# A change to a kernel

A Trainium2 kernel in Tile for eight cores. Each change is traced through the code before it is run; then its result is given, and at the end why.

## The inputs

From the reference program:

~~~python
D_MODEL = 1024
BATCH = 1
SEQ = 2048
DEPTH = 2
N_MIXERS = 3
BLOCK = 128
NORM_EPS = 1e-6
SB_HEADS = 16
SB_HEAD_DIM = 64
SB_WIDTH = SB_HEADS * SB_HEAD_DIM
MLA_HEADS = 8
MLA_NOPE_DIM = 128
MLA_ROPE_DIM = 64
MLA_QK_DIM = MLA_NOPE_DIM + MLA_ROPE_DIM
MLA_V_DIM = 128
MLA_Q_RANK = 256
MLA_KV_RANK = 128
MLA_WIDTH = MLA_HEADS * MLA_V_DIM
ROPE_THETA = 10000.0
SWA_HEADS = 16
SWA_KV_HEADS = 4
SWA_GROUP = SWA_HEADS // SWA_KV_HEADS
SWA_HEAD_DIM = 64
SWA_WINDOW = 128
SWA_WIDTH = SWA_HEADS * SWA_HEAD_DIM
kernel_name = 'hybrid_sb_mla_swa_gated_trunk'
_drawn_inputs = setup_float32
def setup_float32(seed: int = 0) -> dict:
    key = jax.random.key(0)
    ks = jax.random.split(key, 24)
    sb_in = 4 * SB_WIDTH
    mla_in = MLA_Q_RANK + MLA_KV_RANK + MLA_ROPE_DIM + MLA_WIDTH
    swa_in = SWA_WIDTH + 2 * SWA_KV_HEADS * SWA_HEAD_DIM + SWA_WIDTH
    return {
        'x': jax.random.normal(ks[0], (BATCH, SEQ, D_MODEL), jnp.float32),
        'l0_norm': _gain(ks[1], D_MODEL),
        'l0_w_in': _dense(ks[2], D_MODEL, sb_in),
        'l0_w_out': _dense(ks[3], SB_WIDTH, D_MODEL),
        'l1_norm': _gain(ks[4], D_MODEL),
        'l1_w_in': _dense(ks[5], D_MODEL, mla_in),
        'l1_q_a_norm': _gain(ks[6], MLA_Q_RANK),
        'l1_w_uq': _dense(ks[7], MLA_Q_RANK, MLA_HEADS * MLA_QK_DIM),
        'l1_kv_a_norm': _gain(ks[8], MLA_KV_RANK),
        'l1_w_ukv': _dense(ks[9], MLA_KV_RANK, MLA_HEADS * (MLA_NOPE_DIM + MLA_V_DIM)),
        'l1_q_head_norm': _gain(ks[10], MLA_QK_DIM),
        'l1_k_head_norm': _gain(ks[11], MLA_QK_DIM),
        'l1_w_out': _dense(ks[12], MLA_WIDTH, D_MODEL),
        'l2_norm': _gain(ks[13], D_MODEL),
        'l2_w_in': _dense(ks[14], D_MODEL, swa_in),
        'l2_q_head_norm': _gain(ks[15], SWA_HEAD_DIM),
        'l2_k_head_norm': _gain(ks[16], SWA_HEAD_DIM),
        'l2_sinks': 0.5 * jax.random.normal(ks[17], (SWA_HEADS,), jnp.float32),
        'l2_w_out': _dense(ks[18], SWA_WIDTH, D_MODEL),
        'l3_norm': _gain(ks[19], D_MODEL),
        'l3_w_in': _dense(ks[20], D_MODEL, sb_in),
        'l3_w_out': _dense(ks[21], SB_WIDTH, D_MODEL),
    }
def setup_float32(seed=0):
    import zlib
    import numpy as np
    out = dict(_drawn_inputs(seed))
    spreads = {}
    factors = {'l0_norm': 4.636,
     'l1_norm': 8.0,
     'l1_q_a_norm': 8.0,
     'l1_kv_a_norm': 8.0,
     'l1_q_head_norm': 8.0,
     'l1_k_head_norm': 8.0}
    for name, (base, spread) in spreads.items():
        noise = np.random.default_rng([zlib.crc32(name.encode()), seed]).standard_normal(out[name].shape)
        drawn = base * np.exp(spread * noise) if base else spread * noise
        out[name] = __import__('jax').numpy.asarray(drawn.astype(out[name].dtype))
    for name, factor in factors.items():
        out[name] = (out[name] * factor).astype(out[name].dtype)
    return out
def setup_inputs():
    return {k: jnp.asarray(v).astype(jnp.bfloat16) for k, v in setup_float32(0).items()}
~~~

## The kernel

This version passes the check below. Parts that the changes do not touch are left out, as marked.

~~~python
import math
import numpy as np
import ml_dtypes
import concourse.bass as bass
from concourse import mybir
AF = mybir.ActivationFunctionType
OP = mybir.AluOpType
AX = mybir.AxisListType
BF = mybir.dt.bfloat16
F16 = mybir.dt.float16
F32 = mybir.dt.float32
I32 = mybir.dt.int32
GROUPS = [list(range(8))]
S = 2048
D = 1024
# ... lines 16 to 22 left out
class _Off:
    def __init__(self, t, lo):
        self.t, self.lo = t, lo
    def __getitem__(self, idx):
        a, b, c = idx
        return self.t[a, b, c.start - self.lo:c.stop - self.lo]
def _consts():
    ident = np.eye(128, dtype=np.float32)
# ... lines 31 to 33 left out
    ones = np.ones((128, 128), np.float32)
    sel = np.zeros((128, 128), np.float32)
    sel[:64] = 1.0
    fold = np.tile(np.eye(64, dtype=np.float32), (2, 2))
    c = np.concatenate([ident, tri, neg8, ones, sel, fold], axis=1)
    half = 32
    inv = (10000.0 ** (-np.arange(half, dtype=np.float32) / half)).astype(np.float32)
    ang = inv[:, None] * np.arange(S, dtype=np.float32)[None, :]
    cos, sin = np.cos(ang), np.sin(ang)
    cs = np.concatenate([cos, cos, -sin, sin], axis=0).astype(np.float32)
    causal = np.where(i[None, :] <= i[:, None], 0.0, -1.0e9).astype(np.float32)
    dif = np.eye(128, dtype=np.float32) - np.eye(128, k=-1, dtype=np.float32)
# ... lines 46 to 60 stand in the diff
    out = outs[0]
# ... lines 62 to 67 stand in the diff
         tc.sbuf_pool(name="act", bufs=1) as act, \
         tc.sbuf_pool(name="wk", bufs=2) as wk, \
# ... lines 70 to 91 stand in the diff
                in_=ins["l0_w_in"][:, bass.ds(pid * 128 + j * 1024, 128)].rearrange("(k p) f -> p k f", p=128))
        identf = cst.tile([128, 128], F32, name="identf")
        c64 = cst.tile([128, 1], F16, name="c64")
        nc.vector.memset(c64[:], 0.5)
        onesf = cst.tile([128, 128], F32, name="onesf")
        nc.gpsimd.memset(onesf[:], 1.0)
        def rstd(dst, ssq, dim, shape, extra=1.0):
            xs = wk.tile(shape, F32, name=f"nx{len(cnt)}", tag=f"nx{shape[1]}", bufs=1)
            t = wk.tile(shape, F32, name=f"nt{len(cnt)}", tag=f"nt{shape[1]}", bufs=1)
            cnt.append(0)
            nc.vector.tensor_scalar(xs[:], ssq, 1.0 / dim, EPS, OP.mult, OP.add)
            nc.vector.tensor_scalar(dst.bitcast(I32), xs[:].bitcast(I32), -0.5, 1597463007.0, OP.mult, OP.add)
            for it in range(2):
                nc.vector.scalar_tensor_tensor(t[:], dst, -0.5, dst, OP.mult, OP.mult)
# ... lines 106 to 111 stand in the diff
        for a in range(2):
            junk = lp.tile([128, D], BF, name=f"junk{a}", tag="L")
            nc.scalar.activation(junk[:], xn[a][:], AF.Square, accum_out=s0[:, a:a + 1])
# ... lines 115 to 129 stand in the diff
        sg = act.tile([128, S], F16, name="sg")
        v = act.tile([128, 16, 128], F16, name="v")
        dv = act.tile([128, 20, 128], F16, name="dv")
# ... lines 133 to 146 stand in the diff
            for n, (j, dst) in enumerate(((0, qT), (1, kT), (3, sg))):
                pp = pm.tile([128, 512], F32, name=f"pj{c}{j}", tag="mm")
                for k in range(8):
                    nc.tensor.matmul(pp[:], w0[:, k, j * 128:(j + 1) * 128], xT[:, :, k, :], start=(k == 0), stop=(k == 7))
                    if k == 3:
                        yield
                nc.vector.tensor_copy(dst[:, cs], pp[:])
                yield
            pv = pm.tile([128, 4, 128], F32, name=f"pv{c}", tag="mm")
            for t in range(4):
                for k in range(8):
                    for e in range(2):
                        nc.tensor.matmul(pv[e * 64:(e + 1) * 64, t, :], xT[:, t * 2 + e, k, :], w0[:, k, 256:384],
                                         start=(k == 0), stop=(k == 7), skip_group_check=True)
                if t == 1:
                    yield
            nc.vector.tensor_copy(v[:, c * 4:c * 4 + 4, :], pv[:])
            yield
            if c == 0:
                nc.gpsimd.memset(v0n[:], 0.0)
                nc.vector.tensor_scalar(v0n[0:1, :], v[0:1, 0, :], -1.0, None, OP.mult)
                pb = pm.tile([128, 128], F32, name="pb", tag="mm")
                nc.tensor.matmul(pb[:], ones, v0n[:], start=True, stop=True)
                nc.vector.tensor_copy(v0b[:], pb[:])
            lo = 4 * c - 1 if c else 0
            for part in range(2 if c else 1):
                if part:
                    pd = pm.tile([128, 128], F32, name=f"pd{c}1", tag="mm")
                    blocks = [4 * c - 1]
                else:
                    pd = pm.tile([128, 4, 128], F32, name=f"pd{c}0", tag="mm")
                    blocks = range(4 * c, 4 * c + 4)
                for b in blocks:
                    dst = pd[:] if part else pd[:, b - 4 * c, :]
                    end = b == 4 * c + 3
                    nc.tensor.matmul(dst, dif, v[:, b, :], start=True, stop=end)
                    if not end:
                        nc.tensor.matmul(dst, nxt, v[:, b + 1, :], start=False, stop=True)
                if part:
                    nc.vector.tensor_copy(dv[:, c * 5 - 1, :], pd[:])
                else:
                    nc.vector.tensor_copy(dv[:, c * 5:c * 5 + 4, :], pd[:])
# ... lines 189 to 194 stand in the diff
                lt = L[c, j]
                for tb in range(max(0, j - 4 * c), 4):
                    for h in range(2):
                        nc.tensor.matmul(C[:, j, tb, h:h + 1], lt[:, h, tb * 128:(tb + 1) * 128], ones[:, 0:1], start=True, stop=True)
            for j in range(4 * c + 3, -1, -1):
                lo = max(0, j - 4 * c) * 128
                ts = slice(c * 512 + lo, (c + 1) * 512)
                z = pz.tile([128, 2, 512], F32, name=f"za{c}_{j}", tag="z")
                for h in range(2):
# ... lines 204 to 210 stand in the diff
                if j >= 4 * c:
                    blk = lt[:, :, lo:lo + 128]
                    nc.gpsimd.affine_select(out=blk, in_=blk, pattern=[[0, 2], [1, 128]], compare_op=OP.is_gt, fill=0.0,
                                            base=0, channel_multiplier=-1)
                L[c, j] = lt
                if j + 2 <= 4 * c + 3:
                    colsum(j + 2)
# ... lines 218 to 224 stand in the diff
                nc.vector.tensor_tensor(cum[:, j + 1, lo:4, :], cum[:, j + 2, lo:4, :], C[:, j + 1, lo:4, :], OP.add)
# ... lines 226 to 240 stand in the diff
                o = po.tile([128, 4, 2, 64], F32, name=f"o{c}_{j}", tag="o")
                jc, ji = j // 4, j % 4
                slot = jc * 5 + (3 if i == 3 else 4 if ji == 3 else ji)
                for tb in range(lo, 4):
                    for h in range(2):
                        nc.tensor.matmul(o[:, tb, h, :], at[:, h, tb * 128:(tb + 1) * 128], dv[:, slot, h * 64:(h + 1) * 64],
                                         start=True, stop=True)
# ... lines 248 to 255 stand in the diff
                z = pz.tile([128, 2, 512], F32, name=f"zb{c}_{j}", tag="z")
                lt = L.pop((c, j))
                for h in range(2):
                    nc.tensor.matmul(z[:, h, lo:512], tri, lt[:, h, lo:512], start=True, stop=True)
                at = wk.tile([128, 2, 512], F16, name=f"at{c}_{j}", tag="at", bufs=3)
                nc.scalar.activation(at[:, :, lo:512], z[:, :, lo:512], AF.Exp)
                if i >= 0:
                    blk = at[:, :, lo:lo + 128]
                    nc.gpsimd.affine_select(out=blk, in_=blk, pattern=[[0, 2], [1, 128]], compare_op=OP.is_gt, fill=0.0,
                                            base=0, channel_multiplier=-1)
# ... lines 266 to 297 stand in the diff
        gqa = cst.tile([128, 2], BF, name="gqa")
        gkva = cst.tile([128, 1], BF, name="gkva")
        g1 = cst.tile([128, 8], BF, name="g1")
        gn = cst.tile([128, 1], F32, name="gn")
        K = {}
        def hold(dst, srct):
            nc.gpsimd.tensor_copy(dst, srct)
        def load_small():
            uq = ins["l1_w_uq"][:, :].rearrange("(k p) f -> p k f", p=128)
            nc.sync.dma_start(out=wq[:, :, 0:192], in_=uq)
            nc.sync.dma_start(out=wq[:, :, 192:224], in_=uq[:, :, 160:192])
# ... lines 309 to 328 left out
            nc.gpsimd.tensor_tensor(gn[:], K["gqn"][:], K["gkn"][:], OP.mult)
            for c in range(2):
                nc.gpsimd.tensor_scalar(csk[:, c, :], csk[:, c, :], K["gkr"][:, 0:1], None, OP.mult)
        def load_wo(dst, name):
            for q in range(4):
                nc.sync.dma_start(out=dst[:, 2 * q:2 * q + 2, :],
                                  in_=ins[name][256 * q:256 * q + 256, :].rearrange("(k p) f -> p k f", p=128))
        def load_w1():
            wi = ins["l1_w_in"][:, :].rearrange("(k p) f -> p k f", p=128)
            nc.sync.dma_start(out=w1[:, :, 0:448], in_=wi[:, :, 0:448])
            nc.sync.dma_start(out=w1[:, :, 448:480], in_=wi[:, :, 416:448])
# ... lines 340 to 357 stand in the diff
                pp = pm.tile([128, 4, 128], F32, name=f"op{C}{m2}", tag="mm")
                for m in range(4):
                    mm = m2 * 4 + m
                    nc.tensor.matmul(pp[:, m, :], xr[:, C, mm * 128:(mm + 1) * 128], ident, start=True, stop=False)
                    for k in range(8):
# ... lines 363 to 371 stand in the diff
            yield
            r1 = wk.tile([128, 128], F32, name=f"r1{C}", tag="r1", bufs=1)
            rstd(r1[:], ps[:], D, [128, 128])
            pay = wk.tile([128, 5, 128], F16, name=f"pay{C}", tag="pay", bufs=1)
            pl = pm.tile([128, 4, 128], F32, name=f"pl{C}", tag="mm")
            for m in range(4):
                for k in range(8):
# ... lines 379 to 388 stand in the diff
            nc.tensor.matmul(ps2[:, 1, :], ones, sq2[:, 2, :], start=True, stop=False)
            nc.tensor.matmul(ps2[:, 1, :], ones, sq2[:, 2, :], start=False, stop=True)
            nc.tensor.matmul(ps2[:, 2, :], sel, sq2[:, 3, :], start=True, stop=True)
            nc.vector.tensor_scalar(pay[:, 4, :], ps2[:, 2, :], 1.0 / 64, None, OP.mult)
            r2 = wk.tile([128, 256], F32, name=f"r2{C}", tag="r2", bufs=1)
            rstd(r2[:], ps2[:, 0:2, :].rearrange("p a b -> p (a b)"), 256, [128, 256])
            for m in range(2):
                nc.vector.scalar_tensor_tensor(pay[:, m, :], lat[:, m, :], gqa[:, m:m + 1], r2[:, 0:128], OP.mult, OP.mult)
            nc.vector.scalar_tensor_tensor(pay[:, 2, :], lat[:, 2, :], gkva[:, 0:1], r2[:, 128:256], OP.mult, OP.mult)
            kc = wk.tile([128, 128], F16, name=f"kc{C}", tag="kc", bufs=1)
            nc.vector.tensor_tensor(kc[:], lat[:, 3, :], csk[:, C, :], OP.mult)
            pk = pm.tile([128, 128], F32, name=f"pk{C}", tag="mm")
            nc.tensor.matmul(pk[:], fold, kc[:], start=True, stop=True)
# ... lines 402 to 418 stand in the diff
            gt = G[C]
# ... lines 420 to 438 stand in the diff
                s1 = wk.tile([128, 512], BF, name=f"s1{c}", tag="th")
                nc.scalar.activation(s1[:], pn[:], AF.Square)
                nc.vector.tensor_scalar(qn[:, cs], pn[:], gn[:, 0:1], None, OP.mult)
                pr = pm.tile([128, 512], F32, name=f"pr{c}", tag="mm")
                for k in range(2):
                    nc.tensor.matmul(pr[:], wq[:, k, 128:256], lat(k), start=(k == 0), stop=(k == 1))
                s2 = wk.tile([128, 512], BF, name=f"s2{c}", tag="sl")
                nc.scalar.activation(s2[:], pr[:], AF.Square)
                nc.vector.scalar_tensor_tensor(qr[:, cs], pr[:], K["gqr"][:, 0:1], csq[:], OP.mult, OP.mult)
                yield
                ps = pm.tile([128, 4], F32, name=f"psq{c}", tag="mm")
# ... lines 450 to 455 left out
                pk = pm.tile([128, 512], F32, name=f"pkn{c}", tag="mm")
                nc.tensor.matmul(pk[:], wkv[:, 0:128], lat(2), start=True, stop=True)
                s3 = wk.tile([128, 512], BF, name=f"s3{c}", tag="th")
                nc.scalar.activation(s3[:], pk[:], AF.Square)
                kt = wk.tile([128, 512], F32, name=f"kt{c}", tag="tmp", bufs=3)
                nc.vector.tensor_copy(kt[:], pk[:])
                ps2 = pm.tile([128, 4], F32, name=f"psk{c}", tag="mm")
# ... lines 463 to 468 left out
                prk = pm.tile([128, 512], F32, name=f"prk{c}", tag="mm")
                for t in range(4):
                    dgk = wk.tile([128, 128], F32, name=f"dgk{c}{t}", tag="dgk")
                    nc.vector.tensor_scalar(dgk[:], identf[:], rkc[:, t:t + 1], None, OP.mult)
                    nc.tensor.matmul(prk[:, t * 128:(t + 1) * 128], onesf[:], dgk[:], start=True, stop=True)
                nc.vector.tensor_tensor(kn[:, cs], kt[:], prk[:], OP.mult)
                nc.vector.tensor_tensor(kr[:, cs].rearrange("p (a b) -> p a b", a=4), lat(3),
                                        prk[:].rearrange("p (a b) -> p a b", a=4), OP.mult)
                yield
                pv = pm.tile([128, 4, 128], F32, name=f"pvm{c}", tag="mm")
                for t in range(4):
# ... lines 480 to 590 stand in the diff
~~~

## The check

Each version is built for the chip and then run in the instruction-level simulator with its race detector on. The run must end, and the outputs must be finite and agree with the reference within bounds. A version can fail by a data race, a semaphore race, a deadlock, NaN or inf, wrong values, a read of memory that it has not written, or a refusal by the build. The simulator fills memory that was never written with NaN and refuses most reads of bytes that still belong to an earlier tile. Tile gives a tile its slot at its first write; tiles of one tag take their slots in the order in which the code first writes them, while other ready work may be reordered; a deadlock over slots is found when the kernel is built. The race detector takes semaphore waits and drains, with what follows from them, as order. Queue order serves between TensorE's matmuls and transposes, except in the row-tile case below; on another engine it does not order a compute instruction's write after an earlier compute instruction's read, whatever the distance. It also counts as data races, when nothing orders them, two engines on one PSUM bank and 32-partition quadrant, reads included; two matmuls from different row tiles of one tiling mode into one bank and quadrant; and two Pool instructions in which different Q7 cores both read or both write the same 16 partitions, the cores being counted from each operand's start partition. A wait on an engine's compute instruction covers its earlier compute instructions. Most reads of SBUF or PSUM bytes last written under another tensor's name are refused, padding included.

## Change 1, to the kernel above

~~~diff
--- before.py
+++ after.py
@@ -46,15 +46,23 @@
     nxt = np.zeros((128, 128), np.float32)
     nxt[0, 127] = -1.0
     return np.concatenate([c, causal, dif, nxt], axis=1).astype(ml_dtypes.bfloat16), cs
-def _mix(main, filler, n):
-    for _ in main:
-        for _ in range(n):
-            if next(filler, StopIteration) is StopIteration:
-                break
-def _run(*gens):
-    for g in gens:
-        for _ in g:
-            pass
+class _Fill:
+    def __init__(self):
+        self.gens = []
+    def add(self, *gens):
+        self.gens.extend(gens)
+    def step(self, n=1):
+        while n and self.gens:
+            try:
+                next(self.gens[0])
+                n -= 1
+            except StopIteration:
+                self.gens.pop(0)
+    def drain(self):
+        self.step(10 ** 9)
+def _space(n):
+    for _ in range(n):
+        yield
 def kernel(tc, ins, outs):
     nc = tc.nc
     x = ins["x"]
@@ -62,6 +70,7 @@
     c_np, cs_np = _consts()
     c_dram = nc.inline_tensor(c_np)
     cs_dram = nc.inline_tensor(cs_np)
+    csh_dram = nc.inline_tensor(cs_np.astype(np.float16))
     pid = nc.sync.partition_id()
     with tc.sbuf_pool(name="cst", bufs=1) as cst, \
          tc.sbuf_pool(name="wp", bufs=1) as wp, \
@@ -70,22 +79,26 @@
          tc.sbuf_pool(name="lp", bufs=13) as lp, \
          tc.psum_pool(name="pz", bufs=2) as pz, \
          tc.psum_pool(name="pm", bufs=2) as pm, \
-         tc.psum_pool(name="po", bufs=2) as po:
+         tc.psum_pool(name="po", bufs=2) as po, \
+         tc.manual_schedule():
+        warm = cst.tile([128, 2], F32, name="warm")
+        nc.vector.memset(warm[:], 0.0)
+        nc.scalar.activation(warm[:, 0:1], warm[:, 1:2], AF.Softplus)
         xn = []
         for a in range(2):
             t = lp.tile([128, D], BF, name=f"xn{a}", tag="L")
             for b in range(2):
                 nc.sync.dma_start(out=t[b * 64:(b + 1) * 64, :], in_=x[0, bass.ds(pid * 64 + (2 * a + b) * 512, 64), :])
             xn.append(t)
-        gbc = wk.tile([128, D], BF, name="gbc", tag="lat", bufs=1)
-        nc.gpsimd.dma_start(gbc[:], ins["l0_norm"][:].partition_broadcast(128))
+        g0 = cst.tile([128, 8], BF, name="g0")
+        nc.sync.dma_start(g0[:], ins["l0_norm"][:].rearrange("(k p) -> p k", p=128))
         cb = cst.tile([128, 9 * 128], BF, name="cb")
         nc.sync.dma_start(cb[:], c_dram[:, :])
         ident, tri, ones, sel, fold = (cb[:, 0:128], cb[:, 128:256], cb[:, 384:512], cb[:, 512:640], cb[:, 640:768])
         causal = cb[:, 768:896]
         dif = cb[:, 896:1024]
         nxt = cb[:, 1024:1152]
-        w0 = wp.tile([128, 8, 512], BF, name="w0")
+        w0 = wp.tile([128, 8, 512], BF, name="w0", tag="w0")
         for j in (0, 1, 3, 2):
             nc.sync.dma_start(
                 out=w0[:, :, j * 128:(j + 1) * 128],
@@ -106,6 +119,14 @@
                 nc.vector.tensor_tensor(t[:], t[:], xs[:], OP.mult)
                 nc.vector.scalar_tensor_tensor(dst, t[:], 1.5, dst, OP.add, OP.mult)
         cnt = []
+        x01 = wp.tile([128, 2, 8, 8, 64], F16, name="x01", tag="x01")
+        x23 = wp.tile([128, 2, 8, 8, 64], F16, name="x23", tag="x23")
+        xc = [x01[:, 0], x01[:, 1], x23[:, 0], x23[:, 1]]
+        def gather_x(c):
+            with tc.collective(replica_groups=GROUPS, shared_outs=[xc[c]], sems=1) as cc:
+                (r,) = cc.sems
+                inc = cc.remote_dma_broadcast_einops(xc[c], xh[:, :, c * 64:(c + 1) * 64], remote_sem=r, repeat="R p k t -> S p R k t")
+                cc.wait_inc(r, inc, acquire=[xc[c]])
         xh = wk.tile([128, 8, 256], F16, name="xh", tag="sq1", bufs=1)
         s0 = wk.tile([128, 2], F32, name="s0", tag="s0", bufs=1)
         r0 = wk.tile([128, 2], F32, name="r0", tag="r0", bufs=1)
@@ -115,15 +136,16 @@
         for a in range(2):
             rstd(r0[:, a:a + 1], s0[:, a:a + 1], D, [128, 1])
             t = lp.tile([128, D], F16, name=f"xs{a}", tag="L")
-            nc.vector.scalar_tensor_tensor(t[:], xn[a][:], r0[:, a:a + 1], gbc[:], OP.mult, OP.mult)
+            nc.vector.tensor_scalar(t[:], xn[a][:], r0[:, a:a + 1], None, OP.mult)
             for q in range(2):
                 pp = pm.tile([128, 4, 128], F32, name=f"xt{a}{q}", tag="mm")
                 for k in range(4):
                     kk = q * 4 + k
                     nc.tensor.matmul(pp[:, k, :], t[:, kk * 128:(kk + 1) * 128], ident, start=True, stop=True)
-                eng = nc.scalar.copy if q else nc.vector.tensor_copy
-                eng(xh[:, q * 4:q * 4 + 4, a * 128:(a + 1) * 128], pp[:])
-        x1 = act.tile([128, 2, 8, 128], F16, name="x1")
+                qs = slice(q * 4, q * 4 + 4)
+                nc.vector.tensor_tensor(xh[:, qs, a * 128:(a + 1) * 128], pp[:], g0[:, qs].unsqueeze(2).to_broadcast([128, 4, 128]), OP.mult)
+            gather_x(2 * a)
+            gather_x(2 * a + 1)
         x1g = wk.tile([128, 8, 128], F16, name="x1g", bufs=1)
         qT = act.tile([128, S], F16, name="qT")
         kT = act.tile([128, S], F16, name="kT")
@@ -133,14 +155,6 @@
         v0n = act.tile([128, 128], F16, name="v0n")
         v0b = act.tile([128, 128], F32, name="v0b")
         og = act.tile([128, S], F16, name="og")
-        xc = {}
-        def gather_x(c):
-            dst = wp.tile([128, 8, 8, 64], F16, name=f"xc{c}", tag="xc", bufs=2)
-            with tc.collective(replica_groups=GROUPS, shared_outs=[dst[:]], sems=1) as cc:
-                (r,) = cc.sems
-                inc = cc.remote_dma_broadcast_einops(dst[:], xh[:, :, c * 64:(c + 1) * 64], remote_sem=r, repeat="R p k t -> S p R k t")
-                cc.wait_inc(r, inc, acquire=[dst[:]])
-            xc[c] = dst
         def proj0(c):
             cs = slice(c * 512, (c + 1) * 512)
             xT = xc[c]
@@ -189,6 +203,9 @@
             yield
         L = {}
         W = {}
+        A = {}
+        TH = {}
+        OA = {}
         def phase_a(c):
             C = po.tile([128, 16, 4, 2], F32, name=f"C{c}", tag="o")
             def colsum(j):
@@ -204,7 +221,7 @@
                     hp = slice(h * 64, h * 64 + 64)
                     nc.tensor.matmul(z[:, h, lo:512], kT[hp, j * 128:(j + 1) * 128], qT[hp, ts], start=True, stop=True)
                 if lo:
-                    lt = _Off(lp.tile([128, 2, 512 - lo], F16, name=f"L{c}_{j}", tag=f"L{lo}", bufs=1), lo)
+                    lt = _Off(lp.tile([128, 2, 512 - lo], F16, name=f"L{c}_{j}", tag=f"L{lo}", bufs=2), lo)
                 else:
                     lt = lp.tile([128, 2, 512], F16, name=f"L{c}_{j}", tag="L")
                 nc.scalar.activation(lt[:, :, lo:512], z[:, :, lo:512], AF.Softplus, scale=0.125)
@@ -218,7 +235,7 @@
                 yield
             colsum(1)
             colsum(0)
-            cum = wk.tile([128, 17, 4, 2], F32, name=f"cum{c}", tag="cum", bufs=1)
+            cum = wk.tile([128, 17, 4, 2], F32, name=f"cum{c}", tag="cum", bufs=2)
             nc.gpsimd.memset(cum[:, 0:4 * c + 5], 0.0)
             for j in range(4 * c + 2, -2, -1):
                 lo = max(0, j + 1 - 4 * c)
@@ -226,15 +243,16 @@
             W[c] = cum
             yield
         def phase_b(c):
-            cs = slice(c * 512, (c + 1) * 512)
-            w = wk.tile([128, 17, 4, 2], F32, name=f"w{c}", tag="w", bufs=1)
-            acc = wk.tile([128, 4, 2, 64], F32, name=f"acc{c}", tag="acc", bufs=1)
+            w = wk.tile([128, 17, 4, 2], F32, name=f"w{c}", tag="w", bufs=2)
+            acc = [wk.tile([128, 4, 2, 64], F32, name=f"acc{c}{e}", tag=f"acc{e}", bufs=1) for e in range(2)]
+            A[c] = acc
             pend = []
             def setup():
+                nc.gpsimd.memset(acc[1][:], 0.0)
                 nc.scalar.activation(w[:, 0:4 * c + 5], W[c][:, 0:4 * c + 5], AF.Exp, scale=-1.0)
-                nc.vector.tensor_tensor(acc[:], v0b[:].rearrange("p (h d) -> p h d", h=2).unsqueeze(1).to_broadcast([128, 4, 2, 64]),
+                nc.vector.tensor_tensor(acc[0][:], v0b[:].rearrange("p (h d) -> p h d", h=2).unsqueeze(1).to_broadcast([128, 4, 2, 64]),
                                         w[:, 0].unsqueeze(3).to_broadcast([128, 4, 2, 64]), OP.mult)
-                nc.vector.tensor_tensor(acc[:], acc[:], v[:, 4 * c:4 * c + 4, :].rearrange("p t (h d) -> p t h d", h=2), OP.add)
+                nc.vector.tensor_tensor(acc[0][:], acc[0][:], v[:, 4 * c:4 * c + 4, :].rearrange("p t (h d) -> p t h d", h=2), OP.add)
             def av(j, at):
                 i = j - 4 * c
                 lo = max(0, i)
@@ -248,8 +266,8 @@
                 tmp = wk.tile([128, 4, 2, 64], F32, name=f"tm{c}_{j}", tag="tmp", bufs=3)
                 nc.vector.tensor_tensor(tmp[:, lo:4], o[:, lo:4], w[:, j + 1, lo:4, :].unsqueeze(3).to_broadcast([128, 4 - lo, 2, 64]),
                                         OP.mult)
-                eng = nc.vector if j % 3 == 2 else nc.gpsimd
-                eng.tensor_tensor(acc[:, lo:4], acc[:, lo:4], tmp[:, lo:4], OP.add)
+                e = 0 if j % 3 == 2 or j == 0 else 1
+                (nc.vector, nc.gpsimd)[e].tensor_tensor(acc[e][:, lo:4], acc[e][:, lo:4], tmp[:, lo:4], OP.add)
             for j in range(4 * c + 3, -1, -1):
                 i = j - 4 * c
                 lo = max(0, i) * 128
@@ -266,32 +284,44 @@
                 if j == 4 * c + 3:
                     setup()
                 pend.append((j, at))
-                if len(pend) > 1:
+                if len(pend) > 2:
                     av(*pend.pop(0))
                 yield
             av(*pend.pop(0))
             th = wk.tile([128, 512], F16, name=f"th{c}", tag="th")
-            nc.scalar.activation(th[:], sg[:, cs], AF.Tanh, scale=0.5)
+            nc.scalar.activation(th[:], sg[:, c * 512:(c + 1) * 512], AF.Tanh, scale=0.5)
+            TH[c] = th
+            yield
+            av(*pend.pop(0))
+        def finish_b(c):
+            cs = slice(c * 512, (c + 1) * 512)
+            acc = A[c]
             sl = wk.tile([128, 512], F16, name=f"sl{c}", tag="sl")
-            nc.vector.scalar_tensor_tensor(sl[:], th[:], 1.0, sg[:, cs], OP.add, OP.mult)
-            ah = wk.tile([128, 4, 128], F16, name=f"ah{c}", tag="ah", bufs=1)
-            nc.vector.tensor_copy(ah[:], acc[:].rearrange("p t h d -> p t (h d)"))
-            ot = po.tile([128, 4, 128], F32, name=f"ot{c}", tag="o")
+            nc.vector.scalar_tensor_tensor(sl[:], TH[c][:], 1.0, sg[:, cs], OP.add, OP.mult)
+            yield
+            ah = wk.tile([128, 4, 128], F16, name=f"ah{c}", tag="ah", bufs=2)
+            nc.vector.tensor_tensor(ah[:], acc[0][:].rearrange("p t h d -> p t (h d)"), acc[1][:].rearrange("p t h d -> p t (h d)"), OP.add)
+            yield
+            ot = pm.tile([128, 4, 128], F32, name=f"ot{c}", tag="mm")
             for t in range(4):
                 nc.tensor.matmul(ot[:, t, :], ah[:, t, :], ident, start=True, stop=True)
             nc.vector.scalar_tensor_tensor(og[:, cs], ot[:].rearrange("p t f -> p (t f)"), 0.5, sl[:], OP.mult, OP.mult)
-            yield
-        def exchange(name, src, dt=F16, rearrange=None, repeat=None, shape=None, bufs=1):
-            dst = wp.tile(shape, dt, name=name, tag="xc", bufs=2) if name[:2] in ("ya", "la") else \
-                act.tile(shape, dt, name=name, tag="x" + {"ob": "oa"}.get(name[:2], name[:2]), bufs=bufs)
-            with tc.collective(replica_groups=GROUPS, shared_outs=[dst[:]], sems=1) as cc:
+            if c % 2:
+                C = c // 2
+                OA[C] = exchange(f"oa{C}", og[:, C * 1024:(C + 1) * 1024].rearrange("p (s f) -> p s f", s=8),
+                                 rearrange="R p S f -> S p R f", shape=[128, 8, 128])
+            yield
+        def exchange(name, src, dt=F16, rearrange=None, repeat=None, shape=None, dst=None, tag=None, bufs=1):
+            if dst is None:
+                dst = wp.tile(shape, dt, name=name, tag=tag or "x" + name[:2], bufs=bufs)[:]
+            with tc.collective(replica_groups=GROUPS, shared_outs=[dst], sems=1) as cc:
                 (r,) = cc.sems
-                inc = cc.remote_dma_broadcast_einops(dst[:], src, remote_sem=r, rearrange=rearrange, repeat=repeat)
-                cc.wait_inc(r, inc, acquire=[dst[:]])
+                inc = cc.remote_dma_broadcast_einops(dst, src, remote_sem=r, rearrange=rearrange, repeat=repeat)
+                cc.wait_inc(r, inc, acquire=[dst])
             return dst
         wq = wp.tile([128, 2, 256], BF, name="wq")
         wkv = wp.tile([128, 256], BF, name="wkv")
-        w1 = wp.tile([128, 8, 1536], BF, name="w1")
+        w1 = wp.tile([128, 8, 1536], BF, name="w1", tag="w1")
         xr = act.tile([128, 2, D], BF, name="xr")
         wo0 = wp.tile([128, 8, D], BF, name="wo0", tag="wo")
         csk = cst.tile([128, 2, 128], F32, name="csk")
@@ -340,18 +370,19 @@
             nc.sync.dma_start(out=w1[:, :, 480:512], in_=wi[:, :, 384:416])
             for q in range(4):
                 nc.sync.dma_start(out=w1[:, :, 512 + 256 * q:768 + 256 * q], in_=wi[:, :, 448 + 256 * q:704 + 256 * q])
-        qn = act.tile([128, S], F16, name="qn")
-        qr = act.tile([128, S], F16, name="qr")
-        kn = act.tile([128, S], F16, name="kn")
-        kr = act.tile([128, S], F16, name="kr")
-        vm = act.tile([128, 16, 128], F16, name="vm")
         gm = og
         X = {}
         G = {}
+        def late_tiles():
+            nonlocal x1, vm, qn, qr, kn, kr
+            t = wp.tile([128, 4096], F16, name="late", tag="w0")
+            x1 = t[:, 0:2048].rearrange("p (c m t) -> p c m t", c=2, m=8)
+            vm = t[:, 2048:4096].rearrange("p (b f) -> p b f", b=16)
+            t = wp.tile([128, 4, 2048], F16, name="qk", tag="x23")
+            qn, qr, kn, kr = (t[:, i] for i in range(4))
+        x1 = vm = qn = qr = kn = kr = None
         def mla_in(C):
-            oa = exchange(f"oa{C}", og[:, C * 1024:(C + 1) * 1024].rearrange("p (s f) -> p s f", s=8),
-                          rearrange="R p S f -> S p R f", shape=[128, 8, 128])
-            yield
+            oa = OA[C]
             sq = wk.tile([128, 8, 128], BF, name=f"sq1{C}", tag="sq1", bufs=1)
             for m2 in range(2):
                 ms = slice(m2 * 4, m2 * 4 + 4)
@@ -363,9 +394,12 @@
                         nc.tensor.matmul(pp[:, m, :], wo0[:, k, mm * 128:(mm + 1) * 128], oa[:, k, :], start=False, stop=(k == 7))
                     if m % 2:
                         yield
-                nc.vector.tensor_copy(x1[:, C, ms, :], pp[:])
-                nc.gpsimd.tensor_tensor(x1g[:, ms], x1[:, C, ms], g1[:, ms].unsqueeze(2).to_broadcast([128, 4, 128]), OP.mult)
-                nc.vector.tensor_tensor(sq[:, ms], x1[:, C, ms], x1[:, C, ms], OP.mult)
+                (nc.scalar.copy if C else nc.vector.tensor_copy)(x1[:, C, ms, :], pp[:])
+                nc.vector.tensor_tensor(x1g[:, ms], pp[:], g1[:, ms].unsqueeze(2).to_broadcast([128, 4, 128]), OP.mult)
+                if C:
+                    nc.scalar.activation(sq[:, ms], pp[:], AF.Square)
+                else:
+                    nc.gpsimd.tensor_tensor(sq[:, ms], x1[:, C, ms], x1[:, C, ms], OP.mult)
             ps = pm.tile([128, 128], F32, name=f"ssq1{C}", tag="mm")
             for k in range(8):
                 nc.tensor.matmul(ps[:], ones, sq[:, k, :], start=(k == 0), stop=(k == 7))
@@ -379,10 +413,22 @@
                     nc.tensor.matmul(pl[:, m, :], w1[:, k, m * 128:(m + 1) * 128], x1g[:, k, :], start=(k == 0), stop=(k == 7))
                 if m % 2:
                     yield
+            gt = wk.tile([128, 8, 128], F16, name=f"gt{C}", tag="sq1", bufs=1)
+            def gates(m2):
+                pg = pm.tile([128, 4, 128], F32, name=f"pg{C}{m2}", tag="mm")
+                for m in range(4):
+                    mm = m2 * 4 + m
+                    for k in range(8):
+                        nc.tensor.matmul(pg[:, m, :], w1[:, k, 512 + mm * 128:512 + (mm + 1) * 128], x1g[:, k, :],
+                                         start=(k == 0), stop=(k == 7))
+                    if m % 2:
+                        yield
+                nc.vector.tensor_tensor(gt[:, m2 * 4:m2 * 4 + 4, :], pg[:], r1[:].unsqueeze(1).to_broadcast([128, 4, 128]), OP.mult)
             lat = wk.tile([128, 4, 128], F32, name=f"lat{C}", tag="lat", bufs=1)
             nc.vector.tensor_tensor(lat[:], pl[:], r1[:].unsqueeze(1).to_broadcast([128, 4, 128]), OP.mult)
             sq2 = wk.tile([128, 4, 128], BF, name=f"sq2{C}", tag="sq2", bufs=1)
             nc.vector.tensor_tensor(sq2[:], lat[:], lat[:], OP.mult)
+            yield from gates(0)
             ps2 = pm.tile([128, 3, 128], F32, name=f"ssq2{C}", tag="mm")
             nc.tensor.matmul(ps2[:, 0, :], ones, sq2[:, 0, :], start=True, stop=False)
             nc.tensor.matmul(ps2[:, 0, :], ones, sq2[:, 1, :], start=False, stop=True)
@@ -402,17 +448,7 @@
             nc.vector.tensor_copy(pay[:, 3, :], pk[:])
             X[C] = exchange(f"la{C}", pay[:], repeat="R p f t -> S p R f t", shape=[128, 8, 5, 128])
             yield
-            gt = wk.tile([128, 8, 128], F16, name=f"gt{C}", tag="sq1", bufs=1)
-            for m2 in range(2):
-                pg = pm.tile([128, 4, 128], F32, name=f"pg{C}{m2}", tag="mm")
-                for m in range(4):
-                    mm = m2 * 4 + m
-                    for k in range(8):
-                        nc.tensor.matmul(pg[:, m, :], w1[:, k, 512 + mm * 128:512 + (mm + 1) * 128], x1g[:, k, :],
-                                         start=(k == 0), stop=(k == 7))
-                    if m % 2:
-                        yield
-                nc.vector.tensor_tensor(gt[:, m2 * 4:m2 * 4 + 4, :], pg[:], r1[:].unsqueeze(1).to_broadcast([128, 4, 128]), OP.mult)
+            yield from gates(1)
             G[C] = gt
             yield
         def mla_gate(C):
@@ -420,19 +456,23 @@
             tt = wk.tile([128, 8, 128], F16, name=f"tt{C}", tag="lat", bufs=1)
             nc.scalar.activation(tt[:], gt[:], AF.Tanh, scale=0.5)
             nc.vector.scalar_tensor_tensor(gt[:], tt[:], 1.0, gt[:], OP.add, OP.mult)
-            G[C] = exchange(f"ga{C}", gt[:], rearrange="R p S f -> S p R f", shape=[128, 8, 128])
+            G[C] = exchange(f"ga{C}", gt[:], rearrange="R p S f -> S p R f", shape=[128, 8, 128], bufs=2)
         sc = 1.0 / math.sqrt(192.0)
         rqc = act.tile([128, 16], F32, name="rqc")
         def mla_up(C):
             la = X[C]
+            cq = []
+            for n in range(2):
+                t = wk.tile([128, 512], F16, name=f"csq{C}{n}", tag="csq", bufs=2)
+                nc.sync.dma_start(t[:], csh_dram[:, (2 * C + n) * 512:(2 * C + n + 1) * 512])
+                cq.append(t)
             for n in range(2):
                 rs = slice(n * 4, n * 4 + 4)
                 c = C * 2 + n
                 cs = slice(c * 512, (c + 1) * 512)
                 def lat(f):
                     return la[:, rs, f, :]
-                csq = wk.tile([128, 512], F32, name=f"csq{c}", tag="csq", bufs=1)
-                nc.sync.dma_start(csq[:], cs_dram[:, cs])
+                csq = cq[n]
                 pn = pm.tile([128, 512], F32, name=f"pn{c}", tag="mm")
                 for k in range(2):
                     nc.tensor.matmul(pn[:], wq[:, k, 0:128], lat(k), start=(k == 0), stop=(k == 1))
@@ -480,111 +520,158 @@
                     nc.tensor.matmul(pv[:, t, :], la[:, n * 4 + t, 2, :], wkv[:, 128:256], start=True, stop=True)
                 nc.vector.tensor_copy(vm[:, c * 4:c * 4 + 4, :], pv[:])
                 yield
-        def mla_attn(tb):
-            ga = G[tb // 8]
+        P = {}
+        def attn_s(tb, u):
             n = (tb + 1) * 128
             ts = slice(tb * 128, (tb + 1) * 128)
-            nt = (n + 1023) // 1024
-            zs = []
-            mx = wk.tile([128, 2], F32, name=f"mx{tb}", tag="mx")
-            for u in range(nt):
-                w = min(1024, n - u * 1024)
+            w = min(1024, n - u * 1024)
+            if u == 0:
+                P[tb] = (wk.tile([128, 2], F32, name=f"nm{tb}", tag="nm", bufs=3), wk.tile([128, 2], F32, name=f"sm{tb}", tag="sm", bufs=3), [])
+            nm, sm, p = P[tb]
+            if n <= 512:
+                z = pm.tile([128, 512], F32, name=f"s{tb}_{u}", tag="mm")
+            else:
                 z = pz.tile([128, 1024], F32, name=f"s{tb}_{u}", tag="z")
-                for b in range(0, w, 512):
-                    e = min(512, w - b)
-                    ks = slice(u * 1024 + b, u * 1024 + b + e)
-                    last = u * 1024 + b + e == n
-                    nc.tensor.matmul(z[:, b:b + e], qn[:, ts], kn[:, ks], start=True, stop=False)
-                    nc.tensor.matmul(z[:, b:b + e], qr[:, ts], kr[:, ks], start=False, stop=not last)
-                    if last:
-                        nc.tensor.matmul(z[:, b + e - 128:b + e], ident, causal, start=False, stop=True)
-                nc.vector.reduce_max(mx[:, u:u + 1], z[:, 0:w], axis=AX.X)
-                zs.append((z, w))
-            nm = wk.tile([128, 1], F32, name=f"nm{tb}", tag="nm")
+            for b in range(0, w, 512):
+                e = min(512, w - b)
+                ks = slice(u * 1024 + b, u * 1024 + b + e)
+                last = u * 1024 + b + e == n
+                nc.tensor.matmul(z[:, b:b + e], qn[:, ts], kn[:, ks], start=True, stop=False)
+                nc.tensor.matmul(z[:, b:b + e], qr[:, ts], kr[:, ks], start=False, stop=not last)
+                if last:
+                    nc.tensor.matmul(z[:, b + e - 128:b + e], ident, causal, start=False, stop=True)
+            mx = wk.tile([128, 1], F32, name=f"mx{tb}{u}", tag="mx")
+            nc.vector.reduce_max(mx[:], z[:, 0:w], axis=AX.X)
+            nc.vector.tensor_scalar(nm[:, u:u + 1], mx[:], rqc[:, tb:tb + 1], -1.0, OP.mult, OP.mult)
+            pu = lp.tile([128, 1024], F16, name=f"p{tb}_{u}", tag="L")
+            p.append(pu)
+            nc.scalar.activation(pu[:, 0:w], z[:, 0:w], AF.Exp, bias=nm[:, u:u + 1], scale=rqc[:, tb:tb + 1],
+                                 accum_out=sm[:, u:u + 1])
+        def attn_n(tb):
+            nm, sm, p = P[tb]
+            nt = len(p)
+            rs = wk.tile([128, 2], F32, name=f"rs{tb}", tag="rs")
+            dg = [wk.tile([128, 128], F16, name=f"dg{tb}{u}", tag="dg", bufs=4) for u in range(nt)]
             if nt == 2:
-                nc.vector.tensor_tensor(mx[:, 0:1], mx[:, 0:1], mx[:, 1:2], OP.max)
-            nc.vector.tensor_scalar(nm[:], mx[:, 0:1], rqc[:, tb:tb + 1], -1.0, OP.mult, OP.mult)
-            p = [lp.tile([128, 1024], F16, name=f"p{tb}_{u}", tag="L") for u in range(nt)]
-            sm = wk.tile([128, 2], F32, name=f"sm{tb}", tag="sm")
-            for u, (z, w) in enumerate(zs):
-                nc.scalar.activation(p[u][:, 0:w], z[:, 0:w], AF.Exp, bias=nm[:, 0:1], scale=rqc[:, tb:tb + 1],
-                                     accum_out=sm[:, u:u + 1])
-            rs = wk.tile([128, 1], F32, name=f"rs{tb}", tag="rs")
-            if nt == 2:
-                nc.vector.tensor_tensor(rs[:], sm[:, 0:1], sm[:, 1:2], OP.add)
-                nc.vector.reciprocal(rs[:], rs[:])
+                nt_ = wk.tile([128, 1], F32, name=f"nn{tb}", tag="nn")
+                f = wk.tile([128, 2], F32, name=f"f{tb}", tag="f")
+                nc.vector.tensor_tensor(nt_[:], nm[:, 0:1], nm[:, 1:2], OP.min)
+                nc.scalar.activation(f[:], nm[:], AF.Exp, bias=nt_[:, 0:1], scale=-1.0)
+                nc.vector.tensor_tensor(sm[:], sm[:], f[:], OP.mult)
+                nc.vector.tensor_tensor(rs[:, 0:1], sm[:, 0:1], sm[:, 1:2], OP.add)
+                nc.vector.reciprocal(rs[:, 0:1], rs[:, 0:1])
+                for u in range(2):
+                    nc.vector.tensor_scalar(dg[u][:], ident, f[:, u:u + 1], rs[:, 0:1], OP.mult, OP.mult)
             else:
-                nc.vector.reciprocal(rs[:], sm[:, 0:1])
-            dg = wk.tile([128, 128], F16, name=f"dg{tb}", tag="dg")
-            nc.vector.tensor_scalar(dg[:], ident, rs[:, 0:1], None, OP.mult)
+                nc.vector.reciprocal(rs[:, 0:1], sm[:, 0:1])
+                nc.vector.tensor_scalar(dg[0][:], ident, rs[:, 0:1], None, OP.mult)
+            P[tb] = (p, dg)
+        def attn_av(tb):
+            p, dg = P.pop(tb)
+            nt = len(p)
+            ga = G[tb // 8]
+            ts = slice(tb * 128, (tb + 1) * 128)
             pt = [lp.tile([128, 8, 128], F16, name=f"pt{tb}_{u}", tag="L") for u in range(nt)]
             nb = tb + 1
+            o = po.tile([128, 128], F32, name=f"om{tb}", tag="o")
+            def av(b0):
+                for b in range(b0, min(nb, b0 + 4)):
+                    nc.tensor.matmul(o[:], vm[:, b, :], pt[b // 8][:, b % 8, :], start=(b == 0), stop=(b == nb - 1))
             for b0 in range(0, nb, 4):
                 b1 = min(nb, b0 + 4)
                 pp = pm.tile([128, 4, 128], F32, name=f"tp{tb}_{b0}", tag="mm")
                 for b in range(b0, b1):
-                    nc.tensor.matmul(pp[:, b - b0, :], p[b // 8][:, (b % 8) * 128:(b % 8 + 1) * 128], dg[:], start=True, stop=True)
-                eng = nc.scalar.copy if (b0 // 4) % 2 else nc.vector.tensor_copy
+                    nc.tensor.matmul(pp[:, b - b0, :], p[b // 8][:, (b % 8) * 128:(b % 8 + 1) * 128], dg[b // 8][:], start=True, stop=True)
+                eng = nc.vector.tensor_copy if (b0 // 4) % 3 == 0 else nc.scalar.copy
                 eng(pt[b0 // 8][:, b0 % 8:b0 % 8 + b1 - b0, :], pp[:, 0:b1 - b0, :])
-            o = po.tile([128, 128], F32, name=f"om{tb}", tag="o")
-            for b in range(nb):
-                nc.tensor.matmul(o[:], vm[:, b, :], pt[b // 8][:, b % 8, :], start=(b == 0), stop=(b == nb - 1))
+                if b0:
+                    av(b0 - 4)
+                if b0 % 8 == 4:
+                    yield
+            av((nb - 1) // 4 * 4)
             nc.vector.scalar_tensor_tensor(gm[:, ts], o[:], 0.5, ga[:, tb % 8, :], OP.mult, OP.mult)
+            yield
+        def attn(tbs):
+            prev = None
+            for tb in tbs:
+                for u in range(tb // 8 + 1):
+                    attn_s(tb, u)
+                    yield
+                if prev is not None:
+                    yield from attn_av(prev)
+                attn_n(tb)
+                prev = tb
+            yield from attn_av(prev)
         def mla_out(C):
             oa = exchange(f"ob{C}", gm[:, C * 1024:(C + 1) * 1024].rearrange("p (s f) -> p s f", s=8),
-                          rearrange="R p S f -> S p R f", shape=[128, 8, 128])
+                          rearrange="R p S f -> S p R f", shape=[128, 8, 128], tag="xoa")
+            yield
+            yb = wp.tile([128, 2, 8, 512], BF, name=f"yb{C}", tag=("wo", "w1")[C])
             for n in range(2):
                 pp = pm.tile([128, 512], F32, name=f"fo{C}{n}", tag="mm")
+                for m in range(4):
+                    nc.tensor.matmul(pp[:, m * 128:(m + 1) * 128], x1[:, C, n * 4 + m, :], ident, start=(m == 0), stop=False)
                 for k in range(8):
-                    nc.tensor.matmul(pp[:], oa[:, k, :], wo1[:, k, n * 512:(n + 1) * 512], start=(k == 0), stop=False)
-                for m in range(4):
-                    nc.tensor.matmul(pp[:, m * 128:(m + 1) * 128], x1[:, C, n * 4 + m, :], ident, start=False, stop=(m == 3))
-                y = wk.tile([128, 512], BF, name=f"y{C}{n}", tag="y", bufs=1)
+                    nc.tensor.matmul(pp[:], oa[:, k, :], wo1[:, k, n * 512:(n + 1) * 512], start=False, stop=(k == 7))
+                    if k == 3:
+                        yield
+                y = wk.tile([128, 512], BF, name=f"y{C}{n}", tag="ah", bufs=2)
                 nc.vector.tensor_copy(y[:], pp[:])
-                ya = exchange(f"ya{C}{n}", y[:], dt=BF, repeat="R p f -> S p R f", shape=[128, 8, 512], bufs=2)
+                ya = exchange(f"ya{C}{n}", y[:], dt=BF, repeat="R p f -> S p R f", dst=yb[:, n])
                 nc.sync.dma_start(out=out[0, C * 1024:(C + 1) * 1024, n * 512:(n + 1) * 512].rearrange("(r p) f -> p r f", p=128),
-                                  in_=ya[:])
+                                  in_=ya)
+                yield
         id_dram = nc.inline_tensor(np.eye(128, dtype=np.float32))
-        gather_x(0)
-        gather_x(1)
-        _run(proj0(0))
-        gather_x(2)
-        f = proj0(1)
-        _mix(phase_a(0), f, 2)
-        _run(f)
-        hold(wq[0:1, 0, 0:1], qT[0:1, 512:513])
-        hold(xr[0:1, :, 0:1], qT[0:1, 512:514].unsqueeze(2))
+        F = _Fill()
+        def main(gen, n):
+            for _ in gen:
+                F.step(n)
+        F.add(proj0(0))
+        F.drain()
+        hold(wq[0:1, 0, 0:1], x23[0:1, 1, 0, 0, 0:1])
+        hold(xr[0:1, :, 0:1], x23[0:1, 1, 0, 0, 0:2].unsqueeze(2))
         load_small()
-        gather_x(3)
-        _run(phase_b(0))
-        hold(wo0[0:1, :, 0:1], kT[0:1, 512:520].unsqueeze(2))
+        hold(wo0[0:1, :, 0:1], x23[0:1, 1, 0, 0, 0:8].unsqueeze(2))
         load_wo(wo0, "l0_w_out")
-        f = proj0(2)
-        _mix(phase_a(1), f, 2)
-        _run(f)
-        hold(w1[0:1, 0, 0:1536:256], kT[0:1, 512:518])
+        hold(w1[0:1, 0, 0:1536:256], x23[0:1, 1, 0, 0, 0:6])
         load_w1()
-        _run(phase_b(1))
-        f = proj0(3)
-        m0 = mla_in(0)
-        next(m0)
-        _mix(phase_a(2), f, 1)
-        _run(f)
-        _run(phase_b(2))
-        _mix(phase_a(3), m0, 1)
-        _run(m0)
+        F.add(proj0(1))
+        main(phase_a(0), 2)
+        F.drain()
+        wo1 = wp.tile([128, 8, D], BF, name="wo1", tag="x01")
+        load_wo(wo1, "l1_w_out")
+        F.add(proj0(2))
+        main(phase_a(1), 1)
+        F.drain()
+        main(phase_b(0), 0)
+        F.add(finish_b(0), proj0(3))
+        main(phase_b(1), 1)
+        F.drain()
+        late_tiles()
+        F.add(finish_b(1), _space(5))
+        main(phase_a(2), 1)
+        F.drain()
+        F.add(mla_in(0))
+        main(phase_b(2), 1)
+        F.drain()
         mla_gate(0)
-        f = mla_up(0)
-        _mix(phase_b(3), f, 1)
-        _run(f)
-        _run(mla_in(1))
+        F.add(finish_b(2), _space(3), mla_up(0))
+        main(phase_a(3), 1)
+        F.drain()
+        F.add(attn(range(4)))
+        main(phase_b(3), 1)
+        F.drain()
+        F.add(finish_b(3))
+        F.drain()
+        F.add(attn(range(4, 8)))
+        F.step(6)
+        m1 = mla_in(1)
+        main(m1, 0)
         mla_gate(1)
-        wo1 = wp.tile([128, 8, D], BF, name="wo1", tag="wo")
-        load_wo(wo1, "l1_w_out")
-        for tb in range(8):
-            mla_attn(tb)
-        _run(mla_up(1))
-        mla_out(0)
-        for tb in range(8, 16):
-            mla_attn(tb)
-        mla_out(1)
+        F.drain()
+        F.add(mla_out(0))
+        main(mla_up(1), 1)
+        F.add(attn(range(8, 16)))
+        F.drain()
+        F.add(mla_out(1))
+        F.drain()
~~~

### Trace

1. The hunks in order.
 - `_mix`/`_run` give way to `_Fill` and `_space`.
 - `csh_dram` is added as an fp16 copy of the cos/sin table.
 - `tc.manual_schedule()` joins the `with`, and a `warm` Softplus is added.
 - `gbc` becomes `g0` [128,8], applied when PSUM is emptied into `xh`.
 - `x01` and `x23` (16384 bytes per partition each) replace the per-chunk `xc` tiles. All four gathers move to the front.
 - The `L{lo}` tags, `cum` and `w` go to 2 buffers. `acc` splits into `acc0` and `acc1`, each `bufs=1`.
 - The tail of `phase_b` moves to `finish_b`, which holds the `oa` exchange. `ot` moves to tag "mm".
 - `late_tiles` reuses tags "w0" and "x23". `wo1` reuses "x01", and `yb` reuses "wo" and "w1".
 - `mla_in` computes its gates in two halves. `mla_up` loads `csq` in fp16.
 - `mla_attn` becomes `attn_s`/`attn_n`/`attn_av`, with a maximum per 1024-column chunk.
 - The driver at the bottom is rewritten.

2. Weight-slot reuse. Does a new tenant come before a reader of the old one? `x01` is read by `proj0(0)` and `proj0(1)`, and both are drained before `load_wo(wo1, ...)`. `w0` and `x23` are last read in `proj0(3)`, drained before `late_tiles()`. The `hold` copies from `x23` are earlier still. `wo0` and `w1` are last read in `mla_in(1)`, which ends before `mla_out(0)` takes "wo" and `mla_out(1)` takes "w1". Sizes agree: `late` is 8192 bytes like `w0`, `qk` 16384 like `x23`, and `yb` 16384 against 16384 and 24576. Closed by the drains.

3. Exchange buffers. `xoa` has one buffer for oa0, oa1, ob0, ob1. oa0 is read in `mla_in(0)`, drained before `finish_b(3)` writes oa1. oa1 is read in `mla_in(1)`, before `mla_out(0)`. `xla` has la0, read by `mla_up(0)`, which is drained inside `phase_a(3)`, before la1. `ga` has two buffers, so ga0 survives until tb 7. Closed.

4. Tag "sq1", one buffer: `xh`, sq10, gt0, sq11, gt1. sq1 is read by the `ssq1` matmuls before `gates(0)` writes `gt`, and `mla_gate(0)` sends gt0 before `mla_in(1)`. Tag "lat": `lat` is last read for `pay` and `kc`, before `tt`. Closed.

5. The split softmax. `nm[:,u]` holds minus the scaled maximum, `nt_` is the minimum of the two, and `f = exp(-nm + nt_)` is exp(M_u − M), at most 1. The sums are scaled by `f`, and `dg[u]` is ident·f·(1/sum). For tb = 15, u = 1 covers blocks 8 to 15 and `dg[b // 8]` selects it. For tb = 3, nt = 1 and only column 0 is used. Values hold.

6. `acc`. `acc[1]` is memset to 0 in `setup`. `e` sends j%3==2 and j==0 to the vector copy and the rest to the Pool copy, and `ah` adds both. With `len(pend) > 2`, two entries remain at the end and two trailing `av` calls take them. Every block is added once, so the values are right.

7. `acc` slots. The driver runs `main(phase_b(0), 0)`, then `F.add(finish_b(0), proj0(3))`, then `main(phase_b(1), 1)`. `main` advances the generator before `F.step`. Trip 1 of `phase_b(1)` is j = 7: z, `at`, then `setup()` writes acc1 of c = 1 (Pool memset) and acc0 of c = 1 (vector). Only then does `finish_b(0)` issue `sl`. Trip 2 issues j = 6, and then `finish_b(0)` issues `ah`, which reads acc0 and acc1 of c = 0. Both tags have one slot. So the first write of the new tile stands in the code before the last read of the old one.

8. Does anything let `ah` overtake? The old kernel had no `tc.manual_schedule()`, so ready work could be reordered and such a write would simply be held. The new context, by its name, keeps the written order. The vector queue is then acc0(c=1) write, `sl`, `ah`. The first waits for the release of acc0(c=0), which needs `ah` behind it in the same queue. The Trainium skill's PSUM page states that the vector queue is strict FIFO, so on the chip nothing overtakes. That is a cycle if the order is kept. What the context does inside the builder is not printed.

9. Compare c = 2 and c = 3. `finish_b(1)` is drained within `phase_a(2)`, before `phase_b(2)`, and `finish_b(2)` within `phase_a(3)`. Those are clear, so only c = 1 has the inversion.

10. Tag "L", `bufs=13`. For c = 3, lo = max(0, j−12)·128, so j = 0..12 make 13 full tiles, all 13 slots. `main(phase_b(3), 1)` with `attn(range(4))` goes: j = 15 (a tile of tag "L384"), then `attn_s(0, 0)`, whose `pu` is tagged "L" and written by the scalar Exp. No full tile has been popped, and the first is at j = 12. In written order the scalar queue is exp(15), p0 exp, exp(14), exp(13), exp(12). p0 exp needs a slot that the j = 12 `tri` matmul frees. That matmul needs the z slot of zb3_14, freed by exp(14), which stands behind p0 exp. This is a second cycle under written order. With reordering allowed it resolves, as p0 exp would only be held.

11. The other `L{lo}` tags. `phase_a(1)` precedes `phase_b(0)`, which needs two buffers, and two are given. `cum` has two as well. Tag "L" then holds 1 + 5 full tiles. `phase_a(2)` comes after `phase_b(1)`, with 9 tiles. These close.

12. Operand legality. Pool in `mla_in` reads `x1` and writes `sq`, both SBUF. The vector ops with `pp` take one PSUM input each. `dgk` and the left-out lines are untouched. The `g0` load is an element-wise DMA, slow but legal. Same-bank reads by two engines (`nc.scalar.copy` and the vector `x1g` on `pp`) are serialised by Tile. No fault.

13. Weighing. The data paths and values hold, and the reuse of weight slots is closed by drains. Two slot inversions remain, at `acc` in `phase_b(1)` and at `pu` in `phase_b(3)`. Each is a cycle if the written order binds and harmless if ready work may pass. Since the change adds a context named for manual order, the likelier outcome is a slot deadlock at build, met first at `acc`. The doubt is only how strictly that context holds the order.

Verdict before the run: it deadlocks (chance of passing: 32 in 100).

### Result

The version deadlocked.

~~~text
concourse.bass_interp.DeadlockException: Deadlock detected!
Tile csq10_2915 (needed by I-2916, InstDMACopy from kernel.py::467) is waiting for a slot of tag 'csq' of pool 'wk' (bufs=2); all of that tag's slots are held by csq00_1819, csq01_1821.
Tile acc11_855 (needed by I-862, InstMemset from kernel.py::251) is waiting for a slot of tag 'acc1' of pool 'wk' (bufs=1); all of that tag's slots are held by acc01_786.
Tile acc10_854 (needed by I-864, InstTensorTensor from kernel.py::253) is waiting for a slot of tag 'acc0' of pool 'wk' (bufs=1); all of that tag's slots are held by acc00_785.
If the tiles on a line above must be live at the same time, raise bufs= for their tag or give some of them another tag.
Core 0, ins I-865, InstTensorTensor from kernel.py::255 deadlocked waiting for instruction I-864, InstTensorTensor from kernel.py::253 to complete in instruction I-865
Core 0, ins I-867, InstTensorScalarPtr from kernel.py::300 deadlocked waiting for instruction I-865, InstTensorTensor from kernel.py::255 to start in instruction I-867
Core 0, ins I-873, InstTensorScalarAffineSelect from kernel.py::282 deadlocked waiting for instruction I-862, InstMemset from kernel.py::251 to start in instruction I-873
Core 0, ins I-875, InstTensorTensor from kernel.py::303 deadlocked waiting for instruction I-867, InstTensorScalarPtr from kernel.py::300 to start in instruction I-875
Core 0, ins I-881, InstTensorScalarAffineSelect from kernel.py::282 deadlocked waiting for instruction I-873, InstTensorScalarAffineSelect from kernel.py::282 to start in instruction I-881
Core 0, ins I-886, InstTensorTensor from kernel.py::267 deadlocked waiting for instruction I-875, InstTensorTensor from kernel.py::303 to start in instruction I-886
Core 0, ins I-887, InstTensorTensor from kernel.py::270 deadlocked waiting for instruction I-862, InstMemset from kernel.py::251 to complete in instruction I-887
[cut]
~~~

## Trying a fix

Steps 7 and 8 found it: `acc11_855` and `acc10_854` wait for `acc01_786` and `acc00_785`; `csq10_2915` likely just follows. Step 10's "L" cycle is the same slip. `ah` must precede `setup()`, and `pu` must follow j = 12; spacing achieves both without more SBUF.

~~~diff
--- before.py
+++ after.py
@@ -646,4 +646,5 @@
         main(phase_b(0), 0)
         F.add(finish_b(0), proj0(3))
+        F.step(2)
         main(phase_b(1), 1)
         F.drain()
@@ -659,5 +660,5 @@
         main(phase_a(3), 1)
         F.drain()
-        F.add(attn(range(4)))
+        F.add(_space(3), attn(range(4)))
         main(phase_b(3), 1)
         F.drain()
~~~

Two steps issue `sl` and `ah` of c = 0 before `phase_b(1)` writes its accumulators. Three empty steps put the first `pu` behind the `tri` matmul of j = 12; each later filler step writes at most one "L" tile, and each j frees one. The 11 filler steps fit into 17. No buffer grows. The remaining risk is a race or an inversion in left-out lines that the deadlock hid. Chance of passing: 76 in 100.

The patched version passed the check.

The run confirms that this pair of edits builds and agrees with the reference in the simulator; it was not run on a chip. No run tested either hunk alone, so the `_space(3)` one is not proven necessary. "`ah` must precede `setup()`" is too strong: as far as slots go, a second buffer for both accumulators would also break that cycle, if SBUF had room for it. "`pu` must follow j = 12" is too strong as well: the cycle of step 10 needs p0's Exp ahead of exp(14) in the scalar queue, so it is broken once exp(14) stands first. The tag `csq` was left as it was, so its line in the message only followed from the stall. The patch cures the fault. It gives up `sl` and `ah` behind the first trips of `phase_b(1)`, and starts `attn` three trips later.

## Why change 1 failed

The deciding rule comes from the code and the message together: a tag with `bufs=1` gives its slot to a new tile only after the old tile's last read, and under `tc.manual_schedule()` an engine's instructions start in the order written. The message shows the second half where a Vector instruction waits for an earlier one "to start". Before the change `phase_b` kept its own tail, so the copy into `ah` read `acc` before the code wrote the next `acc`.

On a chip. The build stops while the instructions are being ordered, so no program exists and nothing reaches a chip.

The trace in hindsight. Steps 7 and 8 decided it. Step 8 left the context's effect as a guess; the message settles that written order binds.

Step 10 is false in its list of the scalar queue, at "p0 exp, exp(14), exp(13)": the second `F.step` also runs `attn_n(0)` and `attn_s(1, 0)`, so p1's Exp stands before exp(13). Its list also leaves out the Exp of `w`, which `setup()` issues between exp(15) and p0's Exp. Its cycle still follows from the code: 13 full tiles (j = 0..12) fill `bufs=13`, and p0's Exp precedes exp(14). No run showed that cycle by itself. The patched version lacks it, since `_space(3)` holds `attn` until the `tri` matmul of j = 12 has been issued.

To carry over. When a kernel gains manual scheduling and a block's tail moves into a filler, check each tag, whatever its `bufs`: when all its slots are held, the use that frees a slot must not stand behind the write that needs it in one engine's queue, nor wait on that write through other instructions. Count which generator advances first.
